# A change to a kernel

A Trainium2 kernel in Tile. Each change is traced through the code before it is run; then its result is given, and at the end why.

## The inputs

From the reference program:

~~~python
D_MODEL = 1024
BATCH = 1
SEQ = 1024
DEPTH = 2
HEAD_DIM = 64
N_HEADS = 4
GROUP_W = N_HEADS * HEAD_DIM
N_GROUPS = 4
D_MIX = N_GROUPS * GROUP_W
ROPE_THETA = 10000.0
ATT_BLOCK = 128
NEG = -1e30
LN_EPS = 1e-5
A_KV_HEADS = 2
A_WINDOW = 128
B_CONV = 4
B_CHUNK = 128
B_FBIAS_LO = 3.0
B_FBIAS_HI = 6.0
C_CHUNK = 64
C_EPS = 1e-6
CMP_LEN = 32
CMP_STRIDE = 16
SLC_LEN = 64
N_SEL = 8
NSA_WINDOW = 512
SLC_QBLOCK = 32
FORCE_SCORE = 1e6
DN_ALPHA = (2.0 * DEPTH) ** 0.25
DN_BETA = (8.0 * DEPTH) ** -0.25
SPLITS = (
    ('a_q', GROUP_W), ('a_k', A_KV_HEADS * HEAD_DIM), ('a_v', A_KV_HEADS * HEAD_DIM), ('a_z', GROUP_W),
    ('b_qk', 2 * GROUP_W), ('b_v', GROUP_W), ('b_if', 2 * N_HEADS), ('b_o', GROUP_W), ('b_z', GROUP_W),
    ('c_q', GROUP_W), ('c_f', GROUP_W), ('c_i', GROUP_W), ('c_z', GROUP_W),
    ('d_q', GROUP_W), ('d_kv', 6 * HEAD_DIM), ('d_g', 3 * N_HEADS), ('d_z', GROUP_W),
)
N_COLS = sum(size for _, size in SPLITS)
def setup_inputs(seed: int = 0) -> dict:
    key = jax.random.key(seed)
    ks = jax.random.split(key, 17)
    f32 = jnp.float32
    nrm = lambda k, shape, s: s * jax.random.normal(k, shape, f32)
    x = jax.random.normal(ks[0], (BATCH, SEQ, D_MODEL), f32)
    ln0_g = 1.0 + nrm(ks[1], (D_MODEL,), 0.02)
    ln0_b = nrm(ks[2], (D_MODEL,), 0.02)
    w_in = nrm(ks[3], (DEPTH, D_MODEL, N_COLS), D_MODEL ** -0.5)
    off_f = _col_offset('b_if') + N_HEADS
    b_in = nrm(ks[4], (DEPTH, N_COLS), 0.02)
    b_in = b_in.at[:, off_f:off_f + N_HEADS].add(jnp.linspace(B_FBIAS_LO, B_FBIAS_HI, N_HEADS, dtype=f32))
    a_sinks = nrm(ks[5], (DEPTH, N_HEADS), 0.5)
    b_conv_w = nrm(ks[6], (DEPTH, B_CONV, 2 * GROUP_W), B_CONV ** -0.5)
    b_conv_b = nrm(ks[7], (DEPTH, 2 * GROUP_W), 0.02)
    c_lb = nrm(ks[8], (DEPTH, GROUP_W), 0.5)
    c_norm_g = 1.0 + nrm(ks[9], (DEPTH, GROUP_W), 0.02)
    d_cmp_pe = nrm(ks[10], (DEPTH, 2, CMP_LEN, HEAD_DIM), 0.02)
    d_cmp_w1 = nrm(ks[11], (DEPTH, 2, CMP_LEN * HEAD_DIM, HEAD_DIM), (CMP_LEN * HEAD_DIM) ** -0.5)
    d_cmp_w2 = nrm(ks[12], (DEPTH, 2, HEAD_DIM, HEAD_DIM), HEAD_DIM ** -0.5)
    w_out = nrm(ks[13], (DEPTH, D_MIX, D_MODEL), DN_BETA * D_MIX ** -0.5)
    ln_g = 1.0 + nrm(ks[14], (DEPTH, D_MODEL), 0.02)
    ln_b = nrm(ks[15], (DEPTH, D_MODEL), 0.02)
    return {'x': x, 'ln0_g': ln0_g, 'ln0_b': ln0_b, 'w_in': w_in, 'b_in': b_in, 'a_sinks': a_sinks,
            'b_conv_w': b_conv_w, 'b_conv_b': b_conv_b, 'c_lb': c_lb, 'c_norm_g': c_norm_g,
            'd_cmp_pe': d_cmp_pe, 'd_cmp_w1': d_cmp_w1, 'd_cmp_w2': d_cmp_w2, 'w_out': w_out,
            'ln_g': ln_g, 'ln_b': ln_b}
def setup_inputs(seed=0):
    import zlib
    import numpy as np
    out = dict(_drawn_inputs(seed))
    spreads = {}
    factors = {'a_sinks': 8.0,
     'b_conv_b': 8.0,
     'c_lb': 6.222,
     'c_norm_g': 8.0,
     'd_cmp_pe': 8.0,
     'd_cmp_w1': 3.998}
    for name, (base, spread) in spreads.items():
        noise = np.random.default_rng([zlib.crc32(name.encode()), seed]).standard_normal(out[name].shape)
        drawn = base * np.exp(spread * noise) if base else spread * noise
        out[name] = jnp.asarray(drawn.astype(out[name].dtype))
    for name, factor in factors.items():
        out[name] = (out[name] * factor).astype(out[name].dtype)
    return out
~~~

## The kernel

This version passes the check below. Parts that the changes do not touch are left out, as marked.

~~~python
import math
from contextlib import ExitStack, nullcontext
import numpy as np
import concourse.bass as bass
import concourse.tile as tile
from concourse import mybir
from concourse._compat import with_exitstack
F32 = mybir.dt.float32
F32R = mybir.dt.float32r
BF16 = mybir.dt.bfloat16
I8 = mybir.dt.int8
AF = mybir.ActivationFunctionType
OP = mybir.AluOpType
AX = mybir.AxisListType
PSUM = bass.MemoryType.PSUM
T, D, DEPTH = 1024, 1024, 2
NT = T // 128
TH = T // 2
NTH = NT // 2
WB, AB, PB, PTB, PER_TILE = 6, 2, 6, 3, 1
SCALE_ORDER, SCALE_ACT = (1, 0, 3, 2), (1, 3)
HD, NH = 64, 4
HORD = (0, 2, 1, 3)
NEG = -1e30
LN_EPS = 1e-5
C_EPS = 1e-6
ALPHA = (2.0 * DEPTH) ** 0.25
BIG = 2.0 ** 63
ROPE_THETA = 10000.0
N_CMP = 63
LEVELS = [1, 2, 4, 8, 16, 32, 64]
OFF = {}
# ... lines 33 to 38 left out
N_COLS = _o
def _r(name, a=0, n=None):
    return list(range(OFF[name] + a, OFF[name] + a + n))
def _perm(base):
    return [base + 64 * (2 * g + r) + d for r in range(2) for g in range(2) for d in range(64)]
_kv = OFF['d_kv']
CHUNKS = {
# ... lines 46 to 62 left out
CH_OFF = {}
# ... lines 64 to 68 left out
COL_ORDER = [c for v in CHUNKS.values() for c in v]
FEAT = ['dx', 'dz', 'cz', 'cf', 'cq', 'az', 'bz', 'bo', 'bq', 'bk']
FB = {}
# ... lines 72 to 75 left out
N_FB = _o
Y_ROWS = _perm(0) + list(range(256, 768)) + _perm(768)
# ... lines 78 to 90 left out
    def tab(pos):
        ang = pos.astype(np.float32)[..., None] * inv
        cs, sn = np.cos(ang).astype(np.float32), np.sin(ang).astype(np.float32)
        return cs, sn
# ... lines 95 to 112 left out
    sel = np.zeros((128, 2, 4, 128), np.float32)
# ... lines 114 to 124 left out
def bc(ap, n, axis):
    dims = [list(x) for x in ap.ap]
    dims.insert(1 + axis, [0, n])
    return bass.AP(tensor=ap.tensor, offset=ap.offset, ap=dims)
def raw(ap, off, dims):
    return bass.AP(tensor=ap.tensor, offset=ap.offset + off, ap=[list(ap.ap[0])] + [list(d) for d in dims])
@with_exitstack
def tile_hybrid(ctx, tc, I, out, dbg=None, depth=DEPTH):
    nc = tc.nc
    V, S, G, PE, SY = nc.vector, nc.scalar, nc.gpsimd, nc.tensor, nc.sync
    def f(ap):
        return ap.bitcast(F32)
    const = ctx.enter_context(tc.tile_pool(name="const", bufs=1))
    fix = ctx.enter_context(tc.tile_pool(name="fix", bufs=1))
    wp = ctx.enter_context(tc.tile_pool(name="wp", bufs=2))
    sm = ctx.enter_context(tc.tile_pool(name="sm", bufs=1))
    mp = ctx.enter_context(tc.tile_pool(name="mp", bufs=1))
    pj = ctx.enter_context(tc.tile_pool(name="pj", bufs=2, space=PSUM))
    psS = ctx.enter_context(tc.tile_pool(name="psS", bufs=3, space=PSUM))
    psT = ctx.enter_context(tc.tile_pool(name="psT", bufs=2, space=PSUM))
    dram = ctx.enter_context(tc.tile_pool(name="dram", bufs=2, space=bass.MemoryType.DRAM))
    psO = ctx.enter_context(tc.tile_pool(name="psO", bufs=1, space=PSUM))
    def cload(name, shape, q=SY):
        t_ = const.tile(shape, F32, name=name + "_sb")
        q.dma_start(t_, I[name])
        return t_
    def row_bc(src):
        return bass.AP(tensor=src.tensor, offset=src.offset, ap=[[0, 128], [1, src.shape[-1]]])
    acc = fix.tile([128, NTH, D], F32, tag="acc", name="acc")
    SY.dma_start(acc[:, 0, :], I['x'][0:128, :])
    ident = cload('ident', [128, 128])
    S.preload_act_table_set("natural_log_exp_and_others")
    def norm(x_t, gb, spread=False, dst=None, halves=False):
        st = sm.tile([128, 2, 6], F32, tag="st", name="st", bufs=2)
        for j in range(2):
            V.bn_stats(out=st[:, j, :], in_=x_t[:, j * 512:(j + 1) * 512])
        mv = sm.tile([128, 2], F32, tag="mv", name="mv", bufs=2)
        V.bn_aggr(out=mv, in_=st)
        ve = sm.tile([128, 4], F32, tag="ve", name="ve", bufs=2)
# ... lines 164 to 168 left out
        if not spread:
            for c_ in cuts:
                mid = V.scalar_tensor_tensor(x_t[:, c_], x_t[:, c_], mv[:, 0:1], gb[0][:, c_], op0=OP.subtract, op1=OP.mult)
        with tc.issue_after(mid.ins) if halves else nullcontext():
            V.tensor_tensor(ve[:, 1:2], ve[:, 2:3], ve[:, 2:3], op=OP.mult)
        V.tensor_tensor(ve[:, 1:2], ve[:, 1:2], ve[:, 0:1], op=OP.mult)
# ... lines 175 to 182 left out
        for j, c_ in enumerate(cuts):
            end = V.scalar_tensor_tensor(x_t[:, c_], x_t[:, c_], ve[:, 3:4], gb[1][:, c_], op0=OP.mult, op1=OP.add)
            if dst is not None:
                (SY if j else S).dma_start(dst[:, c_], x_t[:, c_])
        return end
    def load_gb(g, b, tag=None):
        if tag is not None:
            gb2 = mp.tile([128, 2, D], F32, tag=tag, name="gb2")
            gb = [gb2[:, 0, :], gb2[:, 1, :]]
        else:
            gb = [mp.tile([128, D], F32, tag="P", name="gb", bufs=PB) for _ in range(2)]
        SY.dma_start(gb[0], row_bc(g))
        SY.dma_start(gb[1], row_bc(b))
        return gb
    gb0 = load_gb(I['ln0_g'], I['ln0_b'])
    raw0 = [wp.tile([128, 552], F32, tag="wraw", name="w_raw", bufs=2)[:, :512] for _ in range(2)]
    raw2 = mp.tile([128, 2, 512], F32, tag="P", name="w_raw2", bufs=PB)
    first_raw, splits = raw0 + [raw2[:, 0, :], raw2[:, 1, :]], {}
    for j in range(4):
        o_ = 8 * CH_OFF['dq'] + j * 512
# ... lines 203 to 209 left out
    masks = const.tile([128, 3, 128], F32R, name="masks_r")
    cmask = const.tile([128, NT, 64], F32R, name="cmask_r")
    identr = const.tile([128, 128], F32R, name="ident_r")
    rowok = const.tile([128, 1], F32, name="rowok_sb")
    rope_e = const.tile([32, 2, 64], F32, name="rope_e_sb")
    impk = const.tile([128, NTH, 2, 16], F32, name="impk_sb")
    lvm = const.tile([128, 7, 64], I8, name="lvm_i8")
    sel = const.tile([128, 1024], F32R, name="sel_sb")
    rowsel = const.tile([128, 8], F32, name="rowsel_sb")
    ones = const.tile([128, 128], F32, name="ones")
    G.memset(ones, 1.0)
    c_eps = const.tile([128, 1], F32, name="c_eps")
    G.memset(c_eps, C_EPS)
    ones2 = const.tile([128, 128], F32, name="ones2")
# ... lines 224 to 226 left out
    def load_consts():
        G.tensor_copy(identr, ident)
        for name, dst in (('masks', masks), ('cmask', cmask), ('lvm', lvm), ('sel', sel)):
            d2 = dst.rearrange("p a b -> p (a b)") if len(dst.shape) == 3 else dst
            n = d2.shape[1]
            m_ = mp.tile([128, 1024], F32, tag="P", name="m_", bufs=PB)
            SY.dma_start(m_[:, :n], I[name] if len(I[name].shape) == 2 else I[name].rearrange("p a b -> p (a b)"))
            G.tensor_copy(d2, m_[:, :n])
        for name, dst in (('rowok', rowok), ('rope_e', rope_e), ('impk', impk), ('rowsel', rowsel)):
            SY.dma_start(dst, I[name])
    hT = {}
    def to_feature(h_t, t):
        for j in range(2):
            ps = pj.tile([128, 512], F32, tag="pj", name="ps_t")
            for i in range(4):
                PE.transpose(ps[:, i * 128:(i + 1) * 128], h_t[:, (4 * j + i) * 128:(4 * j + i + 1) * 128], ident)
            hi = hT['hi'][:, 4 * j:4 * j + 4, t * 128:(t + 1) * 128]
            lo = hT['lo'][:, 4 * j:4 * j + 4, t * 128:(t + 1) * 128]
            p3 = ps.rearrange("p (a b) -> p a b", a=4)
            S.copy(out=hi, in_=p3)
            V.tensor_tensor(lo, p3, f(hi), op=OP.subtract)
    def load_piece(src, n, nk=2, w=None, raw_=None):
        if w is None:
            w = wp.tile([128, 2, 552], F32R, tag="W", name="w_split", bufs=WB)
        hi, lo = w[:, 0, :nk * n], w[:, 1, :nk * n]
        if raw_ is None:
            raw_ = wp.tile([128, 552], F32, tag="wraw", name="w_raw", bufs=2)[:, :nk * n]
            SY.dma_start(raw_, src)
        S.copy(out=hi, in_=raw_)
        splits['last'] = G.tensor_tensor(lo, raw_, f(hi), op=OP.subtract)
        if nk == 1:
            return hi, lo
        return hi.rearrange("p (k n) -> p k n", k=nk), lo.rearrange("p (k n) -> p k n", k=nk)
    def load_in(l, ch):
        n = len(CHUNKS[ch])
        o = 8 * CH_OFF[ch]
        return [load_piece(I['w_in'][l, :, o + 2 * q_ * n:o + 2 * (q_ + 1) * n], n,
                           raw_=first_raw.pop(0) if first_raw else None) for q_ in range(4)]
    def proj_tok(l, ch, evac, before=None):
        n = len(CHUNKS[ch])
        W = load_in(l, ch)
        bias = wp.tile([128, 276], F32, tag="bias", name="bias", bufs=1)
        SY.dma_start(bias[:, :n], row_bc(I['b_row'][l, CH_OFF[ch]:CH_OFF[ch] + n]))
        for t in range(NTH):
            if before is not None:
                before(t)
            ps = pj.tile([128, 512], F32, tag="pj", name="ps_p")
            for k in range(8):
                a = hT['hi'][:, k, t * 128:(t + 1) * 128]
                b = hT['lo'][:, k, t * 128:(t + 1) * 128]
                hi, lo = W[k // 2][0][:, k % 2, :], W[k // 2][1][:, k % 2, :]
                PE.matmul(ps[:, :n], a, hi, start=(k == 0), stop=False)
                PE.matmul(ps[:, :n], a, lo, start=False, stop=False)
                PE.matmul(ps[:, :n], b, hi, start=False, stop=(k == 7))
            evac(t, ps[:, :n], bias)
    def proj_feat(l, ch, evac):
        n = len(CHUNKS[ch])
        W = load_in(l, ch)
        for m in range(n // 128):
            ps = pj.tile([128, 512], F32, tag="pj", name="ps_f")
# ... lines 287 to 295 left out
    def sigmoid_to(e, src, nb):
        S.activation(out=e, in_=src, func=AF.Exp, scale=-1.0, bias=nb)
        V.tensor_scalar(e, e, BIG, None, op0=OP.min)
        S.activation(out=e, in_=e, func=AF.Ln, bias=1.0)
        S.activation(out=e, in_=e, func=AF.Exp, scale=-1.0)
    def rope(dst, src, H, ctab, stab, P=128, twice=False):
        t1 = sm.tile([128, 4, 64], F32, tag="rp1", name="rp1")[:P, :H]
        t2 = sm.tile([128, 4, 64], F32, tag="rp2", name="rp2")[:P, :H]
        G.tensor_tensor(t1.rearrange("p h (z d) -> p (h z) d", z=2), src.rearrange("p h (z d) -> p (h z) d", z=2),
                        bc(ctab, 2 * H, 0), op=OP.mult)
        sb = bc(stab, H, 0)
        G.tensor_tensor(t2[:, :, 0:32], src[:, :, 32:64], sb, op=OP.mult)
        G.tensor_tensor(t2[:, :, 32:64], src[:, :, 0:32], sb, op=OP.mult)
        if twice:
            t1, t2 = bc(t1, 2, 1), bc(t2, 2, 1)
        G.tensor_tensor(dst[..., 0:32], t1[..., 0:32], t2[..., 0:32], op=OP.subtract)
        G.tensor_tensor(dst[..., 32:64], t1[..., 32:64], t2[..., 32:64], op=OP.add)
    def stack_k(src, dst, P, w, extra=None):
        H = src.shape[1]
        ps = psT.tile([64, 4, 128], F32, tag="T", name="ps_k")
        for h in range(H):
            PE.transpose(ps[:, h, :P], src[:, h, :], ident[:P, :P])
        S.copy(out=dst[0:64], in_=ps[:, :H, :w])
        if extra is not None:
            S.copy(out=extra, in_=ps[:, 0, :w])
        V.tensor_tensor(dst[64:128], ps[:, :H, :w], f(dst[0:64]), op=OP.subtract)
    def stack_q(q_t):
        ps = psT.tile([128, 512], F32, tag="T", name="ps_q")
        for h in range(NH):
            PE.transpose(ps[:, h * 128:(h + 1) * 128], q_t[:, 128 * h:128 * h + 128], ident)
        A1 = mp.tile([128, 4, 128], F32R, tag="A1", name="A1", bufs=AB)
        A2 = mp.tile([128, 4, 128], F32R, tag="A2", name="A2", bufs=AB)
        a1 = A1.rearrange("p a b -> p (a b)")
        S.activation(out=a1, in_=ps, func=AF.Copy, scale=HD ** -0.5)
        V.scalar_tensor_tensor(A2.rearrange("p a b -> p (a b)"), ps, HD ** -0.5, f(a1), op0=OP.mult, op1=OP.subtract)
        return A1, A2
    def scores(i, k0, A1, A2, kcols, Kblk, weigh, win, sink=None, A3=None):
# ... lines 333 to 336 left out
        stt = sm.tile([128, 4, 2, 4], F32, tag="stt", name="stt", bufs=3)
        P = []
        for c, (a, b) in enumerate(cuts):
# ... lines 340 to 342 left out
            Pc = [mp.tile([128, 2, 512], F32, tag="P", name="P", bufs=PB) for _ in range(2)]
            P.append(Pc)
            for h0 in range(0, NH, hb):
                Sp = psS.tile([128, 512], F32, tag="S", name="S_ps")[:, :hb * n].rearrange("p (h k) -> p h k", h=hb)
# ... lines 347 to 396 left out
    def values(sc, Vt, O, first, last):
        k0, cuts, P = sc
        nk = cuts[-1][1] // 128
        for c, (a, b) in enumerate(cuts):
            for kb in range(a // 128, b // 128):
                ps = psT.tile([128, 4, 128], F32, tag="T", name="ps_pt")
                for h in range(NH):
                    PE.transpose(ps[:, h, :], P[c][h // 2][:, h % 2, kb * 128 - a:kb * 128 - a + 128], ident)
                PT = mp.tile([128, 4, 128], F32, tag="PT", name="PT", bufs=PTB)
                if kb % 2:
# ... lines 407 to 409 left out
                for g in range(2):
                    PE.matmul(O[64 * g:64 * g + 64, :], Vt(k0 + kb, g),
                              PT[:, 2 * g:2 * g + 2, :].rearrange("p a b -> p (a b)"),
                              start=(first and kb == 0), stop=(last and kb == nk - 1))
    lay, hd, later = {}, {}, []
    def groups(stage):
        l, hf = stage // 2, stage % 2
        T0 = NTH * hf
        if hf == 0:
            fb = sm.tile([128, 2, N_FB], F32, tag="fb", name="fb", bufs=2)
# ... lines 420 to 423 left out
        gi = sm.tile([128, NTH, 20], F32, tag="gi", name="gi")
        def pb(ch, m):
            j = FB[ch] + m
            return fb[:, 0, j:j + 1], fb[:, 1, j:j + 1]
        def new_y():
            return mp.tile([128, 2, 2, TH], F32R, tag="Y", name="Y")
        def y_split(Y, t, yf):
            y3 = yf.rearrange("p (a b) -> p a b", a=2)
            hi = Y[:, 0, :, t * 128:(t + 1) * 128]
            S.copy(out=hi, in_=y3)
            G.tensor_tensor(Y[:, 1, :, t * 128:(t + 1) * 128], y3, f(hi), op=OP.subtract)
        last = stage == 2 * depth - 1
        def load_out(grp, keep=(None,) * 4):
            return [load_piece(I['w_out'][l, grp, j], 512, 1, keep[j]) for j in range(4)]
        def out_proj(grp, Y, first, W=None, tiles=range(NTH), more=None):
            W = W or load_out(grp)
            for t in tiles:
                for c2 in range(2):
                    ps = pj.tile([128, 512], F32, tag="pj", name="ps_o")
                    terms = [(W, Y, t * 128)] + ([more + (0,)] if more else [])
                    for z, (W_, Y_, y0) in enumerate(terms):
                        for k in range(2):
                            hi, lo = W_[2 * c2 + k]
                            a = Y_[:, 0, k, y0:y0 + 128]
                            b = Y_[:, 1, k, y0:y0 + 128]
                            PE.matmul(ps, a, hi, start=(z == 0 and k == 0), stop=False)
                            PE.matmul(ps, a, lo, start=False, stop=False)
                            PE.matmul(ps, b, hi, start=False, stop=(k == 1 and z == len(terms) - 1))
                    a_ = acc[:, t, c2 * 512:(c2 + 1) * 512]
                    if first:
# ... lines 454 to 456 left out
            if dbg is not None and l == 0:
                yb = mp.tile([128, 2, TH], F32, tag="P", name="dbg_y", bufs=PB)
                V.tensor_tensor(yb, f(Y[:, 0]), f(Y[:, 1]), op=OP.add)
                SY.dma_start(dbg[hf, :, 2 * grp:2 * grp + 2, :], yb)
        def proj_silu(ch, Z, scale=None):
            def ev(m, ps):
                b, nb = pb(ch, m)
                z = Z[:, m, :]
                sigmoid_to(z, ps, nb)
                if scale is not None:
                    V.tensor_scalar(z, z, scale(m), None, op0=OP.mult)
                V.scalar_tensor_tensor(z, ps, b, z, op0=OP.add, op1=OP.mult)
            proj_feat(l, ch, ev)
        def new_z(nm):
            return mp.tile([128, 2, TH], F32, tag="Z", name=nm, bufs=2)
        def ev_q(dst):
            def ev(t, ps, bias):
                qt = sm.tile([128, 4, 64], F32, tag="qt", name="qt")
                V.tensor_tensor(qt, ps.rearrange("p (h d) -> p h d", h=4), bias[:, :256].rearrange("p (h d) -> p h d", h=4),
                                op=OP.add)
                rope(dst[:, t, :].rearrange("p (h z d) -> p h z d", h=4, z=2), qt, 4, cos[:, T0 + t, :], sin[:, T0 + t, :],
                     twice=True)
            return ev
        def ev_kv(dst, Vt, extra=None, rest=None, T1=T0):
            def ev(t, ps, bias):
                kt = sm.tile([128, 2, 64], F32, tag="qt", name="kt")
                V.tensor_tensor(kt.rearrange("p a b -> p (a b)"), ps[:, 0:128], bias[:, 0:128], op=OP.add)
                V.tensor_tensor(Vt[:, T1 + t].rearrange("p a b -> p (a b)"), ps[:, 128:256], bias[:, 128:256], op=OP.add)
                if rest is not None:
                    V.tensor_tensor(rest[:, t, :], ps[:, 256:276], bias[:, 256:276], op=OP.add)
                kr = sm.tile([128, 2, 64], F32, tag="kr", name="kr")
                rope(kr, kt, 2, cos[:, T0 + t, :], sin[:, T0 + t, :])
                c_ = slice((T1 + t) * 128, (T1 + t + 1) * 128)
                stack_k(kr, dst[:, 0:2, c_], 128, 128, extra=None if extra is None else extra[0:64, c_])
            return ev
        def group_D():
            hT['hi'] = fix.tile([128, 8, TH], F32R, tag="hThi", name="hT_hi")
            hT['lo'] = fix.tile([128, 8, TH], F32R, tag="hTlo", name="hT_lo")
            def bring(t):
                if stage == 0:
                    h_t = acc[:, t, :]
                    with (tc.issue_after(lay['n0'].ins) if t else nullcontext()):
                        lay['n0'] = norm(h_t, gb0, halves=True)
                else:
                    h_t = mp.tile([128, D], F32, tag="P", name="h_t", bufs=PB)
                    SY.dma_start(h_t, hd[hf][t])
                to_feature(h_t, t)
            if hf == 0:
                lay['Vd'] = mp.tile([128, NT, 2, 64], F32, tag="Vd", name="Vd")
                lay['KD'] = mp.tile([128, 3, T], F32R, tag="KD", name="KD")
                lay['vc'] = sm.tile([128, 128], F32, tag="vc", name="vc")
                G.memset(lay['vc'], 0.0)
                lay['Kc'] = sm.tile([128, 1, 64], F32R, tag="Kc", name="Kc")
                lay['xtail'] = sm.tile([128, 16], F32, tag="xtail", name="xtail")
            def block_rows():
                for j in range(2):
                    oh = mp.tile([16, 512], F32, tag="P", name="oh", bufs=PB)
                    SY.dma_start(oh, I['onehot'][:, 512 * j:512 * j + 512])
                    G.tensor_copy(lay['KD'][64:80, 2, 512 * j:512 * j + 512], oh)
            Vd, KD, vc, Kc, xtail = (lay[k] for k in ('Vd', 'KD', 'vc', 'Kc', 'xtail'))
            qd = mp.tile([128, NTH, 512], F32, tag="q", name="qd")
            proj_tok(l, 'dq', ev_q(qd), bring)
            if stage == 0:
                with tc.issue_after(splits['last'].ins):
                    load_consts()
            if hf == 0:
                with tc.issue_after(splits['last'].ins):
                    block_rows()
            yield
            XT = mp.tile([128, 2, 544], F32, tag="ca", name="XT")
            SY.dma_start(XT[:, :, 528:544], I['pe'][l])
            kv_rows = (slice(0, 64), slice(64, 128))
            if hf == 1:
                for z, rows in enumerate(kv_rows):
                    G.tensor_copy(XT[rows, z, 0:16], xtail[rows])
            def ev_dx(m, ps):
                b, nb = pb('dx', 0)
                for z, rows in enumerate(kv_rows):
                    S.activation(out=XT[rows, z, 16:528], in_=ps[rows], func=AF.Identity, bias=b[rows])
                    if hf == 0:
                        G.tensor_copy(xtail[rows], XT[rows, z, 512:528])
                V.tensor_copy(XT[64:128, 0, 0:528], XT[0:64, 0, 16:544])
                S.copy(out=XT[0:64, 1, 0:528], in_=XT[64:128, 1, 16:544])
            proj_feat(l, 'dx', ev_dx)
            yield
            w1 = [mp.tile([128, 16, 64], F32, tag="P", name="w1", bufs=PB) for _ in range(2)]
            for z in range(2):
                SY.dma_start(w1[z], I['w1'][l, :, z])
            w2 = sm.tile([128, 64], F32, tag="w2", name="w2")
            SY.dma_start(w2, I['w2'][l])
            nb_, x0, pc = (31, 16, 32) if hf == 0 else (32, 0, 33)
            Hps = psO.tile([128, 256], F32, tag="O", name="Hps")
            for j in range(16):
# ... lines 550 to 552 left out
            hb = sm.tile([128, 1], F32, tag="hb", name="hb")
            V.tensor_copy(hb, Hps[:, pc:pc + 1])
            hx = sm.tile([128, 32], F32, tag="hx", name="hx")
            V.tensor_scalar(hx, Hps[:, 0:32], hb[:, 0:1], None, op0=OP.add)
            hs = sm.tile([128, 32], F32, tag="hs", name="hs")
            sigmoid_to(hs, hx, 0.0)
            V.tensor_tensor(hx, hx, hs, op=OP.mult)
            c_ps = [psS.tile([32, 64], F32, tag="S", name="c_ps") for _ in range(2)]
            for z in range(2):
                PE.matmul(c_ps[z][0:nb_, :], hx[64 * z:64 * z + 64, 0:nb_], w2[64 * z:64 * z + 64, :], start=True, stop=True)
            for g in range(2):
                V.tensor_copy(vc[64 * g + 32 * hf:64 * g + 32 * hf + nb_, 64 * g:64 * g + 64], c_ps[1][0:nb_, :])
            kc = sm.tile([32, 2, 64], F32, tag="Ad", name="kc")
            G.memset(kc, 0.0)
            V.tensor_copy(kc[0:nb_, 0, :], c_ps[0][0:nb_, :])
            rope(kc[:, 1:2, :], kc[:, 0:1, :], 1, rope_e[:, hf, 0:32], rope_e[:, hf, 32:64], P=32)
            stack_k(kc[:, 1:2, :], Kc[:, :, 32 * hf:32 * hf + 32], 32, 32)
            proj_tok(l, 'dkv', ev_kv(KD, Vd, KD[:, 2, :], gi))
            gs = sm.tile([128, NTH, NH, 3], F32, tag="gs", name="gs")
# ... lines 572 to 575 left out
            gc = sm.tile([128, NTH, 2, 2], F32, tag="gc", name="gc")
# ... lines 577 to 579 left out
            Y = new_y()
            nc_ = 32 * (hf + 1)
            yield 'mix'
            def front(t):
# ... lines 584 to 586 left out
                if hf == 1:
                    A3 = mp.tile([80, 4, 128], F32R, tag="A3", name="A3", bufs=AB)
                    G.tensor_copy(A3[0:64], f(A2[0:64]))
                Sc = psS.tile([128, 512], F32, tag="S", name="Sc")
                Sc3 = Sc[:, :4 * nc_].rearrange("p (h n) -> p h n", h=4)
                PE.matmul(Sc3, identr, bc(cmask[:, i, :nc_], 4, 0), start=True, stop=False)
                for z, h in enumerate(HORD):
                    PE.matmul(Sc3[:, z, :], A1[:, h, :], Kc[:, 0, :nc_], start=False, stop=False)
                    PE.matmul(Sc3[:, z, :], A2[:, h, :], Kc[:, 0, :nc_], start=False, stop=(z == NH - 1))
                cs = sm.tile([128, 4, 4], F32, tag="cs", name="cs")
                V.tensor_reduce(out=cs[:, 0, :], in_=Sc3, axis=AX.X, op=OP.max)
                Pc = sm.tile([128, 4, 64], F32, tag="Ad", name="Pc")
                if hf == 0:
                    G.memset(Pc[:, :, 32:64], 0.0)
                P3 = Pc[:, :, :nc_]
                V.tensor_tensor(P3, Sc3, cs[:, 0, :].unsqueeze(2).to_broadcast([128, 4, nc_]), op=OP.subtract)
                S.activation(out=P3, in_=P3, func=AF.Exp)
                V.tensor_reduce(out=cs[:, 1, :], in_=P3, axis=AX.X, op=OP.add)
# ... lines 605 to 609 left out
                if hf == 1:
                    pn = sm.tile([128, 65], F32, tag="pn", name="pn")
# ... lines 612 to 615 left out
                    im = sm.tile([128, 4, 16], F32, tag="im", name="im")
# ... lines 617 to 629 left out
            def middle(t, fr):
                A1, A2, A3, Pc, im, win = fr
                if hf == 1:
                    mt = psT.tile([128, 128], F32, tag="T", name="mt")
                    PE.transpose(mt[0:16, :], im[:, 3, :], ident)
                    V.tensor_copy(A3[64:80], bc(mt[0:16, :], 4, 0))
                slc = scores(T0 + t, 0, A1, A2, lambda h, a, b: KD[:, 0, a:b], KD[0:80, 2, :] if hf else None,
                             gs[:, t, :, 1], 0, A3=A3)
                pcT = psT.tile([128, 2, 128], F32, tag="T", name="pcT")
                for r in range(2):
                    PE.transpose(pcT[:, r, :], Pc[:, 2 * r:2 * r + 2, :].rearrange("p a b -> p (a b)"), ident)
                PcT = mp.tile([128, 4, 128], F32, tag="PT", name="PcT", bufs=PTB)[:, 0:2, :]
                S.copy(out=PcT, in_=pcT)
                O = psO.tile([128, 256], F32, tag="O", name="O")
# ... lines 644 to 650 left out
            for t in range(NTH):
# ... lines 652 to 658 left out
                yf = sm.tile([128, 256], F32, tag="yf", name="yf", bufs=2)
                gated = V.tensor_tensor(yf.rearrange("p (a b) -> p a b", a=2), O.rearrange("p (a b) -> p a b", a=2),
                                        Zd[:, :, t * 128:(t + 1) * 128], op=OP.mult)
                y_split(Y, t, yf)
                with tc.issue_after(gated.ins):
                    for t_ in ((0, 1), (2, 3), (), ())[t]:
                        if later_[t_:]:
# ... lines 666 to 668 left out
        def group_C():
            Vc = mp.tile([128, NTH, 256], F32, tag="Vrec", name="Vc")
            proj_tok(l, 'ci', lambda t, ps, bias: V.tensor_tensor(Vc[:, t, :], ps, bias[:, :256], op=OP.add))
            yield
            if hf == 0:
                cg = sm.tile([128, 2], F32, tag="cg", name="cg")
                SY.dma_start(cg, I['cng'][l])
                lb = sm.tile([128, 2, 8], F32, tag="lb", name="lb")
# ... lines 677 to 679 left out
                else:
                    SY.dma_start(lb[:, :, 0:2], I['clb'])
                    V.tensor_reduce(out=lb[:, :, 2:3], in_=lb[:, :, 0:2], axis=AX.X, op=OP.max)
                    V.tensor_tensor(lb[:, :, 0:2], lb[:, :, 0:2], lb[:, :, 2:3].to_broadcast([128, 2, 2]), op=OP.subtract)
                    S.activation(out=lb[:, :, 0:2], in_=lb[:, :, 0:2], func=AF.Exp)
                    V.tensor_reduce(out=lb[:, :, 2:3], in_=lb[:, :, 0:2], axis=AX.X, op=OP.add)
                    V.reciprocal(lb[:, :, 3:4], lb[:, :, 2:3])
                    V.tensor_tensor(lb[:, :, 0:2], lb[:, :, 0:2], lb[:, :, 3:4].to_broadcast([128, 2, 2]), op=OP.mult)
                    V.tensor_tensor(lb[:, :, 4:5], lb[:, :, 0:1], lb[:, :, 1:2], op=OP.add)
                    V.tensor_tensor(lb[:, :, 6:7], lb[:, :, 4:5], lb[:, :, 0:1], op=OP.subtract)
                    V.tensor_scalar(lb[:, :, 7:8], lb[:, :, 6:7], -1.0, 1.0, op0=OP.mult, op1=OP.add)
                lay['cg'], lay['lb'] = cg, lb
                lay['St'] = sm.tile([128, 2, 64], F32, tag="St", name="St")
            cg, lb, St = lay['cg'], lay['lb'], lay['St']
            KQ = mp.tile([128, 2, NTH, 2, 128], F32, tag="KQ", name="KQ")
            ca = mp.tile([128, NTH, 2, 128], F32, tag="ca", name="ca")
            def ev_cf(m, ps):
                b, nb = pb('cf', m)
                s = ca[:, :, m, :]
                sigmoid_to(s, ps.rearrange("p (c t) -> p c t", c=4), nb)
                V.tensor_scalar(s, s, lb[:, m, 7:8], lb[:, m, 6:7], op0=OP.mult, op1=OP.add)
                V.tensor_scalar(KQ[:, 0, :, m, :], s, -1.0, 1.0, op0=OP.mult, op1=OP.add)
                V.tensor_scalar(s, s, 1.0 / BIG, None, op0=OP.max)
                S.activation(out=s, in_=s, func=AF.Ln)
# ... lines 704 to 708 left out
            def ev_cq(m, ps):
                b, nb = pb('cq', m)
                s, p3 = KQ[:, 1, :, m, :], ps.rearrange("p (c t) -> p c t", c=4)
                sigmoid_to(s, p3, nb)
                V.scalar_tensor_tensor(s, p3, b, s, op0=OP.add, op1=OP.mult)
# ... lines 714 to 718 left out
            Y = new_y()
            yield 'mix'
            def front(c):
                a2 = ca[:, c].rearrange("p m t -> p (m t)")
                E = [mp.tile([128, 4, 256], F32, tag="P", name="E", bufs=PB) for _ in range(2)]
# ... lines 724 to 735 left out
                qe = sm.tile([128, 256], F32, tag="qe", name="qe", bufs=2)
                S.activation(out=qe, in_=a2, func=AF.Exp)
                dec = sm.tile([128, 2], F32, tag="dec", name="dec", bufs=3)
# ... lines 739 to 748 left out
                Ad = sm.tile([128, 2, 2, 64], F32, tag="Ad", name="Ad")
                for part in range(2):
                    SAB = [psS.tile([128, 4, 2, 64], F32, tag="S", name="S_ab") for _ in range(2)]
# ... lines 752 to 775 left out
                Af = mp.tile([128, 2, 2, 128], F32, tag="A1", name="Af", bufs=AB)
# ... lines 777 to 784 left out
            for c in range(NTH):
# ... lines 786 to 789 left out
                if i < NT - 1:
                    kt_ps = psT.tile([128, 256], F32, tag="T", name="kt_ps")
                    for ct in range(2):
                        PE.transpose(kt_ps[:, ct * 128:(ct + 1) * 128], E[1][:, 3, ct * 128:(ct + 1) * 128], ident)
                    kh = sm.tile([128, 4, 64], F32, tag="kh", name="kh")
                    S.copy(out=kh.rearrange("p a b -> p (a b)"), in_=kt_ps)
                O = psO.tile([128, 256], F32, tag="O", name="Oc")
# ... lines 797 to 807 left out
                if i < NT - 1:
                    s_ps = psT.tile([128, 2, 64], F32, tag="T", name="s_ps")
# ... lines 810 to 820 left out
                sq = sm.tile([128, 256], F32, tag="sq", name="sq")
                S.activation(out=sq, in_=O, func=AF.Square)
                ms = psT.tile([128, 256], F32, tag="T", name="ms")
# ... lines 824 to 827 left out
                yf = sm.tile([128, 256], F32, tag="yf", name="yfc", bufs=2)
# ... lines 829 to 833 left out
        def group_A():
            if hf == 0:
                lay['Va'] = mp.tile([128, NTH + 1, 2, 64], F32, tag="Va", name="Va")
                lay['KA'] = mp.tile([128, 2, TH + 128], F32R, tag="KA", name="KA")
                lay['sk'] = sm.tile([128, 2, NH], F32, tag="sk", name="sk")
# ... lines 839 to 846 left out
            qa = mp.tile([128, NTH, 512], F32, tag="q", name="qa")
# ... lines 848 to 852 left out
            Y = new_y()
            yield 'mix'
            def front(t):
                i = T0 + t
                A1, A2 = stack_q(qa[:, t, :])
                k0 = max(0, i - 1)
                return scores(i, k0, A1, A2,
                              lambda h, a, b: KA[:, h // 2, 128 * (k0 - T0 + 1) + a:128 * (k0 - T0 + 1) + b], None,
                              None, 128, sink=sk)
            fr = front(0)
            yield 'front'
            for t in range(NTH):
# ... lines 865 to 867 left out
                O = psO.tile([128, 256], F32, tag="O", name="Oa")
                values(sc, lambda kb, g: Va[:, kb - T0 + 1, g, :], O, True, True)
                yf = sm.tile([128, 256], F32, tag="yf", name="yfa", bufs=2)
# ... lines 871 to 880 left out
        def group_B():
            Vb = mp.tile([128, NTH, NH, 65], F32, tag="Vrec", name="Vb")
            G.memset(Vb[:, :, :, 64:65], 1.0)
            def ev_bv(t, ps, bias):
                V.tensor_tensor(Vb[:, t, :, 0:64], ps.rearrange("p (h d) -> p h d", h=4),
                                bias[:, :256].rearrange("p (h d) -> p h d", h=4), op=OP.add)
            proj_tok(l, 'bv', ev_bv)
            yield
            QK = mp.tile([128, 4, TH], F32, tag="KQ", name="QK")
            if hf == 0:
                lay['cw'] = sm.tile([128, 4, 5], F32, tag="cw", name="cw")
                SY.dma_start(lay['cw'], I['convw'][l])
                lay['ct'] = sm.tile([128, 4, 3], F32, tag="ctail", name="ctail")
                G.memset(lay['ct'], 0.0)
                lay['Cs'] = sm.tile([128, 2, 2, 65], F32, tag="Cs", name="Cs")
                G.memset(lay['Cs'], 0.0)
                lay['m'] = sm.tile([128, 1], F32, tag="mcar", name="mcar")
            cw, ctail, Cs, mcar = lay['cw'], lay['ct'], lay['Cs'], lay['m']
            def ev_conv(base):
                def ev(m, ps):
                    j = base + m
                    b, nb = pb('bq' if base == 0 else 'bk', m)
                    if m == 0:
                        lay['xc'] = mp.tile([128, 2, 3 + TH], F32, tag="ca", name="xc")
# ... lines 905 to 917 left out
            def gate_z():
                Zb = new_z("Zb")
                proj_silu('bz', Zb)
                return Zb
            def gate_o(Zb):
                sb = mp.tile([128, 2, TH], F32, tag="ca", name="sb")
                def ev_bo(m, ps):
                    b, nb = pb('bo', m)
                    s = sb[:, m, :]
                    sigmoid_to(s, ps, nb)
                    G.tensor_tensor(Zb[:, m, :], Zb[:, m, :], s, op=OP.mult)
                proj_feat(l, 'bo', ev_bo)
# ... lines 930 to 933 left out
            lf = mp.tile([128, 4, 128], F32, tag="PT", name="lf", bufs=PTB)
# ... lines 935 to 944 left out
            r_ps = psT.tile([128, 2, 128], F32, tag="T", name="r_ps")
            for z in range(2):
                PE.transpose(r_ps[:, z, :], lf[:, z, :], ident)
            R = mp.tile([128, 4, 128], F32, tag="A2", name="R", bufs=AB)
            rB, rU, rM, rE = (R[:, z, :] for z in range(4))
            rk = sm.tile([128, 4], F32, tag="rk", name="rk")
            rk2 = sm.tile([128, 2, 128], F32, tag="hb4", name="rk2")
            RH = sm.tile([128, 128], F32R, tag="RH", name="RH")
# ... lines 953 to 966 left out
            RB = mp.tile([128, 6, 128], F32R, tag="RB", name="RB")
# ... lines 968 to 974 left out
            u_ps = psT.tile([128, 2, 128], F32, tag="T", name="u_ps")
            PE.transpose(u_ps[:, 0, :], rU, ident)
            PE.transpose(u_ps[:, 1, :], rB, ident)
            uc = sm.tile([128, 2, 4, 4], F32, tag="uc", name="uc")
# ... lines 979 to 986 left out
            Y = new_y() if not last else None
            yield 'mix'
            def front(c):
                i = T0 + c
                cs_ = slice(c * 128, (c + 1) * 128)
                SW = [psS.tile([128, 512], F32, tag="S", name="SW") for _ in range(2)]
# ... lines 993 to 1002 left out
                W = mp.tile([128, 4, 128], F32, tag="A1", name="Wb", bufs=AB)
# ... lines 1004 to 1006 left out
                wl = sm.tile([128, 2, 4], F32, tag="wl", name="wl", bufs=3)
                G.tensor_copy(wl[:, 0, :], W[:, :, 127])
                PTb = mp.tile([128, 4, 128], F32, tag="PT", name="PTb", bufs=PTB)
# ... lines 1010 to 1013 left out
                xb = psT.tile([128, 2, 128], F32, tag="T", name="xb")
                PE.matmul(xb, sel[:, 512 + c * 128:512 + (c + 1) * 128], RB[:, 4:6, :], start=True, stop=True)
                WE = sm.tile([128, 2, 128], F32, tag="sq", name="WE")
                S.activation(out=WE, in_=xb, func=AF.Exp)
                G.tensor_copy(wl[:, 1, 0:2], WE[:, :, 127])
                if i > 0:
                    qw = sm.tile([128, 2, 128], F32, tag="qe", name="qw", bufs=2)
                    G.tensor_tensor(qw, QK[:, 0:2, cs_], WE, op=OP.mult)
                return PTb, qw, wl
            if l < depth - 1:
                hd[hf] = dram.tile([NTH, 128, D], F32, tag=f"hs{hf}", name=f"hs{hf}")
            def finish(t, gb):
                dst = out[(T0 + t) * 128:(T0 + t + 1) * 128, :] if l == depth - 1 else hd[hf][t]
                if T0 + t == NT - 1 and l == depth - 1:
                    norm(acc[:, t, :], gb, dst=dst)
                else:
                    norm(acc[:, t, :], gb, spread=True)
                    SY.dma_start(dst, acc[:, t, :])
            def mixed(c, fr, hb):
                i = T0 + c
                PTb, qw, wl = fr
                ND = psO.tile([128, NH, 65], F32, tag="O", name="ND")
# ... lines 1036 to 1040 left out
                dn = sm.tile([128, 2, NH], F32, tag="dn", name="dn", bufs=2)
# ... lines 1042 to 1046 left out
            def gated(c, hb, Zb):
                h_ps = psT.tile([128, 2, 128], F32, tag="T", name="h_ps")
                for p in range(2):
                    PE.transpose(h_ps[:, p, :], hb[:, 2 * p:2 * p + 2, :].rearrange("p a b -> p (a b)"), ident)
                if Zb is None:
                    Zb = gate_z()
                    gate_o(Zb)
                yf = sm.tile([128, 256], F32, tag="yf", name="yfb", bufs=2)
                V.tensor_tensor(yf.rearrange("p (a b) -> p a b", a=2), h_ps, Zb[:, :, c * 128:(c + 1) * 128], op=OP.mult)
                return Zb, yf
            def state(c, wl):
# ... lines 1058 to 1060 left out
                kt_ps = psT.tile([128, 256], F32, tag="T", name="ktb_ps")
                for p in range(2):
                    PE.transpose(kt_ps[:, p * 128:(p + 1) * 128], QK[:, 2 + p, c * 128:(c + 1) * 128], ident)
                kw = sm.tile([128, 4, 64], F32, tag="kh", name="kw")
                V.tensor_tensor(kw, kt_ps.rearrange("p (h d) -> p h d", h=4),
                                wl[:, 0, :].unsqueeze(2).to_broadcast([128, 4, 64]), op=OP.mult)
                s_ps = psT.tile([128, 2, 2, 65], F32, tag="T", name="sb_ps")
# ... lines 1068 to 1079 left out
            if last:
                hbs = mp.tile([128, NTH, NH, 64], F32, tag="P", name="hbs", bufs=PB)
# ... lines 1082 to 1088 left out
            if last:
                gb = load_gb(I['ln_g'][l], I['ln_b'][l])
                k3 = mp.tile([128, 3, 2, 512], F32R, tag="KD", name="wo_k")
                k1 = mp.tile([128, 2, 512], F32R, tag="Vd", name="wo_v")
                WA, WB_ = load_out(0), load_out(1, [k3[:, 0], k3[:, 1], k3[:, 2], k1])
                for c in range(NTH):
                    YB = mp.tile([128, 2, 2, 128], F32R, tag="P", name="YB", bufs=PB)
# ... lines 1096 to 1102 left out
            for c in range(NTH):
# ... lines 1104 to 1106 left out
                hb = sm.tile([128, NH, 64], F32, tag="hb4", name="hb4")
# ... lines 1108 to 1112 left out
            if not last:
                out_proj(1, Y, False)
                def norm_later(t):
                    if t == 0:
                        gn = mp.tile([128, D], F32, tag="gn", name="gn")
                        bn = mp.tile([128, D], F32, tag="Z", name="bn", bufs=2)
                        SY.dma_start(gn, row_bc(I['ln_g'][l]))
                        SY.dma_start(bn, row_bc(I['ln_b'][l]))
                        lay['gb'] = [gn, bn]
                    finish(t, lay['gb'])
                    SY.dma_start(acc[:, t, :], hd[1 - hf][t])
                later.extend([norm_later] * NTH)
        return [group_D(), group_C(), group_A(), group_B()]
    def norm_ahead(t):
        if t == 0:
            lay['gb'] = load_gb(I['ln0_g'], I['ln0_b'])
            hd[1] = dram.tile([NTH, 128, D], F32, tag="hs1", name="hd1")
        h_t = mp.tile([128, D], F32, tag="P", name="h_a", bufs=PB)
        SY.dma_start(h_t, I['x'][(NTH + t) * 128:(NTH + t + 1) * 128, :])
        norm(h_t, lay['gb'], spread=True)
        SY.dma_start(hd[1][t], h_t)
    def projections(g_, n):
        for _ in range(n):
            if next(g_) == 'mix':
                return True
        return False
# ... lines 1139 to 1153 left out
def prep(inputs):
    g = {k: np.asarray(v) for k, v in inputs.items()}
    L = g['w_in'].shape[0]
# ... lines 1157 to 1169 left out
    a['cng'] = np.ascontiguousarray(g['c_norm_g'].reshape(L, 2, 128).transpose(0, 2, 1))
    def pairs(v):
        lo, hi = v[:, :, :16], v[:, :, 16:]
        kv = [np.concatenate([lo[:, 0], hi[:, 0]], 2), np.concatenate([hi[:, 1], lo[:, 1]], 2)]
        return np.ascontiguousarray(np.stack(kv, 1).swapaxes(2, 3).swapaxes(1, 2))
# ... lines 1175 to 1179 left out
def build(arrays, depth=DEPTH, debug=False):
    import concourse.bacc as _bacc
    nc = _bacc.Bacc("TRN2", target_bir_lowering=False, num_devices=1, dynamic_dma_scratch_size=1024)
    I = {k: nc.dram_tensor(f"in_{k}", v.shape, mybir.dt.from_np(v.dtype), kind="ExternalInput").ap()
         for k, v in arrays.items()}
    out = nc.dram_tensor("out_0", [T, D], F32, kind="ExternalOutput").ap()
    dbg = nc.dram_tensor("dbg", [2, 128, 8, TH], F32, kind="ExternalOutput").ap() if debug else None
    with tile.TileContext(nc, schedule_with_timeline_sim=True) as tc:
        tile_hybrid(tc, I, out, dbg=dbg, depth=depth)
    return nc
def kernel(**inputs):
    from concourse.bass_utils import run_bass_kernel_spmd as _run
    arrays = prep(inputs)
    nc = build(arrays)
    r = _run(nc, [{f"in_{k}": v for k, v in arrays.items()}], core_ids=[0])
    return np.asarray(r.results[0]["out_0"]).reshape(1, T, D)
~~~

## The check

Each version is built for the chip and then run in the instruction-level simulator with its race detector on. The run must end, and the outputs must be finite and agree with the reference within bounds. A version can fail by a data race, a semaphore race, a deadlock, NaN or inf, wrong values, a read of memory that it has not written, or a refusal by the build. The simulator fills memory that was never written with NaN and refuses most reads of bytes that still belong to an earlier tile. Tile gives a tile its slot at its first write; tiles of one tag take their slots in the order in which the code first writes them, while other ready work may be reordered; a deadlock over slots is found when the kernel is built.

## Change 1, to the kernel above

~~~diff
--- before.py
+++ after.py
@@ -224,14 +224,16 @@
     G.memset(ones2, 0.0)
     for j in range(2):
         G.memset(ones2[64 * j:64 * j + 64, 64 * j:64 * j + 64], 1.0)
-    def load_consts():
-        G.tensor_copy(identr, ident)
-        for name, dst in (('masks', masks), ('cmask', cmask), ('lvm', lvm), ('sel', sel)):
+    def cast_consts(pairs):
+        for name, dst in pairs:
             d2 = dst.rearrange("p a b -> p (a b)") if len(dst.shape) == 3 else dst
             n = d2.shape[1]
             m_ = mp.tile([128, 1024], F32, tag="P", name="m_", bufs=PB)
             SY.dma_start(m_[:, :n], I[name] if len(I[name].shape) == 2 else I[name].rearrange("p a b -> p (a b)"))
             G.tensor_copy(d2, m_[:, :n])
+    def load_consts():
+        G.tensor_copy(identr, ident)
+        cast_consts((('masks', masks), ('cmask', cmask)))
         for name, dst in (('rowok', rowok), ('rope_e', rope_e), ('impk', impk), ('rowsel', rowsel)):
             SY.dma_start(dst, I[name])
     hT = {}
@@ -431,7 +433,7 @@
             y3 = yf.rearrange("p (a b) -> p a b", a=2)
             hi = Y[:, 0, :, t * 128:(t + 1) * 128]
             S.copy(out=hi, in_=y3)
-            G.tensor_tensor(Y[:, 1, :, t * 128:(t + 1) * 128], y3, f(hi), op=OP.subtract)
+            return G.tensor_tensor(Y[:, 1, :, t * 128:(t + 1) * 128], y3, f(hi), op=OP.subtract)
         last = stage == 2 * depth - 1
         def load_out(grp, keep=(None,) * 4):
             return [load_piece(I['w_out'][l, grp, j], 512, 1, keep[j]) for j in range(4)]
@@ -516,12 +518,6 @@
             Vd, KD, vc, Kc, xtail = (lay[k] for k in ('Vd', 'KD', 'vc', 'Kc', 'xtail'))
             qd = mp.tile([128, NTH, 512], F32, tag="q", name="qd")
             proj_tok(l, 'dq', ev_q(qd), bring)
-            if stage == 0:
-                with tc.issue_after(splits['last'].ins):
-                    load_consts()
-            if hf == 0:
-                with tc.issue_after(splits['last'].ins):
-                    block_rows()
             yield
             XT = mp.tile([128, 2, 544], F32, tag="ca", name="XT")
             SY.dma_start(XT[:, :, 528:544], I['pe'][l])
@@ -568,6 +564,11 @@
             rope(kc[:, 1:2, :], kc[:, 0:1, :], 1, rope_e[:, hf, 0:32], rope_e[:, hf, 32:64], P=32)
             stack_k(kc[:, 1:2, :], Kc[:, :, 32 * hf:32 * hf + 32], 32, 32)
             proj_tok(l, 'dkv', ev_kv(KD, Vd, KD[:, 2, :], gi))
+            with tc.issue_after(splits['last'].ins):
+                if stage == 0:
+                    load_consts()
+                if hf == 0:
+                    block_rows()
             gs = sm.tile([128, NTH, NH, 3], F32, tag="gs", name="gs")
             gsv = gs.rearrange("p t a b -> p t (a b)")
             S.activation(out=gsv, in_=gi[:, :, 0:12], func=AF.Exp, scale=-1.0)
@@ -659,7 +660,10 @@
                 yf = sm.tile([128, 256], F32, tag="yf", name="yf", bufs=2)
                 gated = V.tensor_tensor(yf.rearrange("p (a b) -> p a b", a=2), O.rearrange("p (a b) -> p a b", a=2),
                                         Zd[:, :, t * 128:(t + 1) * 128], op=OP.mult)
-                y_split(Y, t, yf)
+                low = y_split(Y, t, yf)
+                if stage == 0 and t < 2:
+                    with tc.issue_after(low.ins):
+                        cast_consts(((('lvm', lvm),), (('sel', sel),))[t])
                 with tc.issue_after(gated.ins):
                     for t_ in ((0, 1), (2, 3), (), ())[t]:
                         if later_[t_:]:
~~~

### Trace

1. The diff, hunk by hunk.
   - Hunk 1: `load_consts` is divided. `cast_consts(pairs)` holds the staging loop (tag "P", DMA on the sync queue, cast on `G`). `load_consts` keeps `identr`, `masks`, `cmask` and the four plain DMAs into `rowok`, `rope_e`, `impk`, `rowsel`.
   - Hunk 2: `y_split` returns its `G.tensor_tensor` instruction.
   - Hunk 3: the calls of `load_consts()` and `block_rows()` after `proj_tok(l, 'dq', ...)` go.
   - Hunk 4: both calls come back after `proj_tok(l, 'dkv', ...)`, under `issue_after(splits['last'].ins)`.
   - Hunk 5: in the mixing loop of `group_D`, stage 0, t = 0 casts `lvm` and t = 1 casts `sel`, under `issue_after(low.ins)`.

2. Hunk 1, shapes. `masks` [128,3,128] gives n = 384, `cmask` [128,8,64] gives 512, `lvm` [128,7,64] gives 448, and `sel` is already 2-D with n = 1024. All fit `m_` of 1024 columns, the same tile shape as before. The cast is SBUF to SBUF on GpSimd, with no PSUM operand. The parameter name `pairs` does not meet the function `pairs` inside `prep`, which is another scope. No size grows, so space is settled.

3. Hunk 2. The return value is the builder's instruction, as `splits['last'] = G.tensor_tensor(...)` and `mid.ins` already use it. Callers that ignore it are unaffected. Closed by the existing `.ins` uses on values from the same kind of call.

4. Hunk 5, argument. `((('lvm', lvm),), (('sel', sel),))[t]` gives a one-pair tuple for t = 0 and t = 1. The loop unpacks `name, dst` correctly, and `t < 2` guards the index. For t = 2 and t = 3 nothing is issued.

5. Hunks 3 and 4: which instructions lie between the old place and the new one? At stage 0 (l = 0, hf = 0) the code order after the `dq` projection is: the `XT` work, `proj_feat(l, 'dx', ev_dx)`, `w1` and `w2` loads, `Hps`, `hb`, `hx`, `sigmoid_to(hs, hx, 0.0)`, `c_ps`, `vc`, `kc`, then `rope(kc[:, 1:2, :], kc[:, 0:1, :], 1, rope_e[:, hf, 0:32], rope_e[:, hf, 32:64], P=32)`, then `stack_k(...)` into `Kc`, then `proj_tok(l, 'dkv', ...)`, and only then the new `load_consts()`. Each moved tile must be checked against that span.

6. `identr`, `masks`, `cmask`. The printed readers are `PE.matmul(Sc3, identr, bc(cmask[:, i, :nc_], 4, 0), ...)` in `front`, after `yield 'mix'`. That lies after the new call. `masks` is read in left-out lines (probably `scores`), which also run in the mix part for group D. Printed transposes in the span use `ident`, which `cload` writes at the top. These three are in order for the printed readers.

7. `block_rows`. It writes `KD[64:80, 2, ...]`. The `dkv` evacuation writes `extra[0:64, c_]` of the same plane and `dst[:, 0:2, c_]`, so partitions 64 to 79 of plane 2 are untouched by it. The reader `KD[0:80, 2, :] if hf else None` is at hf = 1, one stage later. At stage 2 hf = 0 again, and the rewrite of a fresh `KD` is again before its reader. This move holds.

8. `rope_e`. Is there a write before the `rope` call at stage 0? The declaration is `rope_e = const.tile([32, 2, 64], F32, name="rope_e_sb")`, which writes nothing. The only printed write is `SY.dma_start(dst, I[name])` in the last loop of `load_consts`. That call now comes after `proj_tok(l, 'dkv', ...)`, while `rope(kc[:, 1:2, :], ...)` precedes it by two statements.
   - In `rope`, `G.tensor_tensor(t1..., src..., bc(ctab, 2 * H, 0), op=OP.mult)` reads `rope_e[:, 0, 0:32]` with H = 1. The two multiplications by `sb` read `rope_e[:, 0, 32:64]`.
   - All three come in the code before any write to those bytes. Partitions 0 to 31, plane 0, all 64 columns are read unwritten.

9. Could the tracking reorder the load ahead? Dependences are recorded from the order of the accesses in the code. With the read recorded first, the later DMA into the same bytes is a write after a read, so it is held behind the `rope` instead of before it. The `issue_after` of hunk 4 adds an edge only from later instructions to `splits['last']`, so it cannot pull the load forward either. On every schedule the read is first.

10. Does an earlier stage supply the data? Stage 0 is the first; `load_consts` has the guard `if stage == 0`. From stage 1 on the table would be in place, but the stage 0 read has already happened. The `const` pool has one buffer, and `rope_e` has its own tile, so no earlier content with the right values exists. The tile has not even had a first write, which is when Tile gives a slot.

11. What would follow from the read: `kc[:, 1, :]` takes its products, `stack_k` moves it into `Kc[:, :, 0:32]`, and `front` multiplies it into `Sc3`. NaN would spread from there, but the unwritten read comes before that consequence.

12. Remaining moved tiles. `rowok`, `impk`, `rowsel` have no printed reader in the span of step 5; their readers are in left-out lines. `sel` has a printed reader in `group_B`, `PE.matmul(xb, sel[:, 512 + ...], ...)`, in its mixing part. Whether the left-out lines of `group_B` or of the driver read `sel` or `lvm` before the loop of `group_D` cannot be seen from the print.

13. Slots of tag "P" in hunk 5. `m_` is one more tile of the tag with six buffers, released after its cast. The cast waits for `low`, a GpSimd instruction traced before it, which needs `yf`. Nothing printed makes `low` need that `m_`. No cycle shows, though the driver lines are left out.

14. Weighing. The certain fault is step 8: at stage 0 the `rope` on `kc` reads `rope_e` before its only printed write, on every schedule. The possible late arrival of `sel` or `lvm` is unseen and ranks below. The forecast is a failure by a read of memory never written, with NaN downstream as the less likely way it is reported.

Verdict before the run: it reads memory that it has not written, or goes out of bounds (chance of passing: 3 in 100).

### Result

The version read memory that it had not written, or went out of bounds.

~~~text
RuntimeError: Attempt to read data for sbuf tensor rope_e_sb_111 (id: 19) accessed memory that's uninitialized
~~~

## Trying a fix

Step 8 found this fault: tensor `rope_e_sb_111` is `rope_e`, read at stage 0 by the `rope` on `kc` before `load_consts()` first writes it. The repair must write it before that read. Only its DMA returns to the `dq` projection; the other constants stay late.

~~~diff
--- before.py
+++ after.py
@@ -235,5 +235,5 @@
         G.tensor_copy(identr, ident)
         cast_consts((('masks', masks), ('cmask', cmask)))
-        for name, dst in (('rowok', rowok), ('rope_e', rope_e), ('impk', impk), ('rowsel', rowsel)):
+        for name, dst in (('rowok', rowok), ('impk', impk), ('rowsel', rowsel)):
             SY.dma_start(dst, I[name])
     hT = {}
@@ -519,4 +519,6 @@
             qd = mp.tile([128, NTH, 512], F32, tag="q", name="qd")
             proj_tok(l, 'dq', ev_q(qd), bring)
+            if stage == 0:
+                SY.dma_start(rope_e, I['rope_e'])
             yield
             XT = mp.tile([128, 2, 544], F32, tag="ca", name="XT")
~~~

The DMA into `rope_e` is now traced before the `rope` on `kc`, so that read waits for a whole write of the [32, 2, 64] table. Later stages keep the contents. No tile or staging slot is added. The remaining risk is a left-out early reader of `rowok`, `impk`, `rowsel`, `lvm` or `sel`, or a slot cycle of tag "P"; the printed readers all come later, so a pass is likely. Chance of passing: 84 in 100.

The patched version passed the check.

The run confirms that loading `rope_e` ahead of the `rope` on `kc` cures the fault; the patched version was not run on a chip. It gives up only the late load of `rope_e`; `rowok`, `impk`, `rowsel` and the casts keep their late place. The message did not name the reading instruction. The same DMA beside the declaration of `rope_e` would also be traced before the read, but was not run.

## Why change 1 failed

A constant's write must be traced before its first reader, because dependences follow the traced order: a later DMA into the same bytes becomes a write after a read and waits for the reader. In the starting kernel `load_consts()` stood right after the `dq` projection, ahead of the `rope`.

A chip would be harmed too: by the code, stage 0 would rotate the compressed keys with whatever bytes SBUF held. That is not run.

The trace in hindsight. Step 8 decided it, with step 9 excluding an early load and step 10 an earlier source.

The counts hold: n is 384, 512, 448 and 1024; three multiplications read 64 columns of one plane.

Steps 6, 12 and 13 left doubts on left-out lines: readers of `masks`, `rowok`, `impk`, `rowsel`, `lvm` and `sel`, and the driver. The patched version keeps the late casts of `masks`, `cmask`, `lvm` and `sel` and the late loads of `rowok`, `impk` and `rowsel`, so its pass settles these doubts in the simulator.

To carry over. When a call that loads several constants is moved later, list every tile it writes and find the first reader of each between the old and the new place, including small tables passed as arguments to helpers such as `rope`.
